# MoE expert loop: low half of the transposed hidden activations formed in PSUM by the tensor engine, with reordered down-projection products and a moved constants tile

A Trainium2 kernel in Tile, reviewed for correctness before it was run.

## The reference

~~~python
import jax, jax.numpy as jnp
from jax import lax
import numpy as np
D_MODEL = 1024
BATCH = 1
SEQ = 256
DEPTH = 2
MLA_HEADS = 6
MLA_NOPE = 64
MLA_ROPE = 32
MLA_V = 64
MLA_Q_RANK = 256
MLA_KV_RANK = 128
ATTN_Q_BLOCK = 128
RET_HEADS = 5
RET_DK = 64
RET_DV = 64
RET_CHUNK = 128
MOBA_HEADS = 5
MOBA_DH = 64
MOBA_BLOCK = 256
MOBA_TOPK = 3
MOBA_Q_CHUNK = 64
ROPE_THETA = 10000.0
LN_EPS = 1e-5
RMS_EPS = 1e-6
D_FF = 2816
N_EXPERTS = 8
TOP_K = 2
D_FF_EXPERT = 3584
DN_ALPHA = (2 * DEPTH) ** 0.25
DN_BETA = (8 * DEPTH) ** -0.25
W_MLA_OUT = MLA_HEADS * MLA_V
W_RET_OUT = RET_HEADS * RET_DV
W_MOBA_OUT = MOBA_HEADS * MOBA_DH
MIX_WIDTH = W_MLA_OUT + W_RET_OUT + W_MOBA_OUT
IN_SIZES = (MLA_Q_RANK, MLA_KV_RANK, MLA_ROPE,
            RET_HEADS * RET_DK, RET_HEADS * RET_DK, RET_HEADS * RET_DV, RET_HEADS * RET_DV,
            MOBA_HEADS * MOBA_DH, MOBA_HEADS * MOBA_DH, MOBA_HEADS * MOBA_DH)
D_IN = sum(IN_SIZES)
N_DENSE = (DEPTH + 1) // 2
N_MOE = DEPTH // 2
kernel_name = "hymba_mla_retnet_moba_deepnorm_moe"
def layer_norm(x, g, b):
    xf = x.astype(jnp.float32)
    mu = jnp.mean(xf, -1, keepdims=True)
    var = jnp.mean(jnp.square(xf - mu), -1, keepdims=True)
    return ((xf - mu) * lax.rsqrt(var + LN_EPS) * g.astype(jnp.float32) + b.astype(jnp.float32)).astype(x.dtype)
def rms_norm(x, g):
    xf = x.astype(jnp.float32)
    y = xf * lax.rsqrt(jnp.mean(jnp.square(xf), -1, keepdims=True) + RMS_EPS)
    return (y * g.astype(jnp.float32)).astype(x.dtype)
def rope_tables(n_pos, dim):
    pos = jnp.arange(n_pos, dtype=jnp.float32)
    inv = ROPE_THETA ** (-jnp.arange(0, dim, 2, dtype=jnp.float32) / dim)
    ang = pos[:, None] * inv[None, :]
    return jnp.cos(ang), jnp.sin(ang)
def apply_rope(x, cos, sin):
    shp = (1, cos.shape[0]) + (1,) * (x.ndim - 3) + (cos.shape[1],)
    c = cos.reshape(shp).astype(x.dtype)
    s = sin.reshape(shp).astype(x.dtype)
    x1, x2 = jnp.split(x, 2, axis=-1)
    return jnp.concatenate([x1 * c - x2 * s, x1 * s + x2 * c], axis=-1)
def mla_attention(c_q, c_kv, k_rope, q_norm_g, kv_norm_g, w_uq, w_ukv, cos, sin):
    B, S, _ = c_q.shape
    H, QB = MLA_HEADS, ATTN_Q_BLOCK
    q = (rms_norm(c_q, q_norm_g) @ w_uq).reshape(B, S, H, MLA_NOPE + MLA_ROPE)
    q_nope = q[..., :MLA_NOPE]
    q_pe = apply_rope(q[..., MLA_NOPE:], cos, sin)
    kv = (rms_norm(c_kv, kv_norm_g) @ w_ukv).reshape(B, S, H, MLA_NOPE + MLA_V)
    k_nope, v = kv[..., :MLA_NOPE], kv[..., MLA_NOPE:]
    k_pe = apply_rope(k_rope, cos, sin)
    scale = (MLA_NOPE + MLA_ROPE) ** -0.5
    nq = S // QB
    qn_blocks = q_nope.reshape(B, nq, QB, H, MLA_NOPE).transpose(1, 0, 2, 3, 4)
    qp_blocks = q_pe.reshape(B, nq, QB, H, MLA_ROPE).transpose(1, 0, 2, 3, 4)
    k_pos = jnp.arange(S)
    def block(args):
        qn, qp, start = args
        s = (jnp.einsum('bqhd,bkhd->bhqk', qn, k_nope)
             + jnp.einsum('bqhd,bkd->bhqk', qp, k_pe)).astype(jnp.float32) * scale
        q_pos = start + jnp.arange(QB)
        s = jnp.where(k_pos[None, :] <= q_pos[:, None], s, -jnp.inf)
        p = jax.nn.softmax(s, axis=-1).astype(v.dtype)
        return jnp.einsum('bhqk,bkhd->bqhd', p, v)
    o = lax.map(block, (qn_blocks, qp_blocks, jnp.arange(nq) * QB))
    return o.transpose(1, 0, 2, 3, 4).reshape(B, S, W_MLA_OUT)
def retention(q, k, v, g, cos, sin):
    B, S, _ = q.shape
    H, C = RET_HEADS, RET_CHUNK
    nc = S // C
    f32 = jnp.float32
    q = apply_rope(q.reshape(B, S, H, RET_DK), cos, sin)
    k = apply_rope(k.reshape(B, S, H, RET_DK), cos, sin) * (RET_DK ** -0.5)
    v = v.reshape(B, S, H, RET_DV)
    log_gamma = jnp.log(1.0 - 2.0 ** (-5.0 - jnp.arange(H, dtype=f32)))
    qc = q.reshape(B, nc, C, H, RET_DK)
    kc = k.reshape(B, nc, C, H, RET_DK)
    vc = v.reshape(B, nc, C, H, RET_DV)
    idx = jnp.arange(C, dtype=f32)
    diff = idx[:, None] - idx[None, :]
    decay_in = jnp.where(diff >= 0, jnp.exp(log_gamma[:, None, None] * jnp.maximum(diff, 0.0)), 0.0)
    intra = jnp.einsum('bnihd,bnjhd->bnhij', qc, kc).astype(f32) * decay_in
    o_intra = jnp.einsum('bnhij,bnjhe->bnihe', intra.astype(v.dtype), vc).astype(f32)
    k_decay = jnp.exp(log_gamma[:, None] * (C - 1.0 - idx))
    kv = jnp.einsum('bnjhd,hj,bnjhe->nbhde', kc.astype(f32), k_decay, vc.astype(f32))
    chunk_decay = jnp.exp(log_gamma * C)[None, :, None, None]
    def step(R, kv_n):
        return R * chunk_decay + kv_n, R
    _, R_prev = lax.scan(step, jnp.zeros((B, H, RET_DK, RET_DV), f32), kv)
    q_decay = jnp.exp(log_gamma[:, None] * (idx + 1.0))
    o_cross = jnp.einsum('bnihd,nbhde,hi->bnihe', qc.astype(f32), R_prev, q_decay)
    o = (o_intra + o_cross).reshape(B, S, H, RET_DV)
    mu = jnp.mean(o, -1, keepdims=True)
    var = jnp.mean(jnp.square(o - mu), -1, keepdims=True)
    o = ((o - mu) * lax.rsqrt(var + RMS_EPS)).reshape(B, S, W_RET_OUT)
    return (jax.nn.silu(g.astype(f32)) * o).astype(q.dtype)
def moba_attention(q, k, v):
    B, S, _ = q.shape
    H, dh, BLK, QC = MOBA_HEADS, MOBA_DH, MOBA_BLOCK, MOBA_Q_CHUNK
    f32 = jnp.float32
    nb = -(-S // BLK)
    Sp = nb * BLK
    pad = Sp - S
    def heads(t):
        t = jnp.pad(t.reshape(B, S, H, dh), ((0, 0), (0, pad), (0, 0), (0, 0)))
        return t.transpose(0, 2, 1, 3)
    q, k, v = heads(q), heads(k), heads(v)
    k_blk = k.reshape(B, H, nb, BLK, dh)
    v_blk = v.reshape(B, H, nb, BLK, dh)
    k_mean = jnp.mean(k_blk.astype(f32), axis=3)
    slopes = 2.0 ** (-8.0 * (jnp.arange(H, dtype=f32) + 1.0) / H)
    n_sel = min(MOBA_TOPK, nb - 1)
    scale = dh ** -0.5
    nqc = Sp // QC
    q_chunks = q.reshape(B, H, nqc, QC, dh).transpose(2, 0, 1, 3, 4)
    bi = jnp.arange(B)[:, None, None, None]
    hi = jnp.arange(H)[None, :, None, None]
    blk_off = jnp.arange(BLK)
    def chunk(args):
        qc, start = args
        blk = start // BLK
        q_pos = start + jnp.arange(QC)
        k_own = lax.dynamic_index_in_dim(k_blk, blk, axis=2, keepdims=False)
        v_own = lax.dynamic_index_in_dim(v_blk, blk, axis=2, keepdims=False)
        own_pos = blk * BLK + blk_off
        s_own = (jnp.einsum('bhqd,bhkd->bhqk', qc, k_own).astype(f32) * scale
                 - slopes[:, None, None] * (q_pos[:, None] - own_pos[None, :]).astype(f32))
        s_own = jnp.where(own_pos[None, :] <= q_pos[:, None], s_own, -jnp.inf)
        if n_sel == 0:
            p = jax.nn.softmax(s_own, axis=-1).astype(v.dtype)
            return jnp.einsum('bhqk,bhkd->bhqd', p, v_own)
        gate = jnp.einsum('bhqd,bhnd->bhqn', qc.astype(f32), k_mean)
        gate = jnp.where(jnp.arange(nb) < blk, gate, -jnp.inf)
        _, sel = lax.top_k(gate, n_sel)
        k_sel = k_blk[bi, hi, sel]
        v_sel = v_blk[bi, hi, sel]
        sel_pos = sel[..., None] * BLK + blk_off
        s_sel = (jnp.einsum('bhqd,bhqnkd->bhqnk', qc, k_sel).astype(f32) * scale
                 - slopes[:, None, None, None] * (q_pos[:, None, None] - sel_pos).astype(f32))
        slot_ok = jnp.arange(n_sel) < blk
        s_sel = jnp.where(slot_ok[:, None], s_sel, -jnp.inf)
        s_all = jnp.concatenate([s_sel.reshape(B, H, QC, n_sel * BLK), s_own], axis=-1)
        p = jax.nn.softmax(s_all, axis=-1).astype(v.dtype)
        p_sel = p[..., :n_sel * BLK].reshape(B, H, QC, n_sel, BLK)
        return (jnp.einsum('bhqnk,bhqnkd->bhqd', p_sel, v_sel)
                + jnp.einsum('bhqk,bhkd->bhqd', p[..., n_sel * BLK:], v_own))
    o = lax.map(chunk, (q_chunks, jnp.arange(nqc) * QC))
    o = o.transpose(1, 0, 3, 2, 4).reshape(B, Sp, W_MOBA_OUT)
    return o[:, :S]
def hybrid_mixer(x, w_in, q_norm_g, kv_norm_g, w_uq, w_ukv, beta_mla, beta_moba, w_o,
                 cos_a, sin_a, cos_b, sin_b):
    h = x @ w_in
    splits = [int(s) for s in np.cumsum(IN_SIZES)[:-1]]
    c_q, c_kv, k_rope, rq, rk, rv, rg, mq, mk, mv = jnp.split(h, splits, axis=-1)
    o_a = rms_norm(mla_attention(c_q, c_kv, k_rope, q_norm_g, kv_norm_g, w_uq, w_ukv, cos_a, sin_a), beta_mla)
    o_b = retention(rq, rk, rv, rg, cos_b, sin_b)
    o_c = rms_norm(moba_attention(mq, mk, mv), beta_moba)
    return jnp.concatenate([o_a, o_b, o_c], axis=-1) @ w_o
def swiglu(x, w_gate, w_up, w_down):
    return (jax.nn.silu(x @ w_gate) * (x @ w_up)) @ w_down
def moe_swiglu(x, w_router, w_gate, w_up, w_down):
    B, S, D = x.shape
    xt = x.reshape(B * S, D)
    logits = (xt @ w_router).astype(jnp.float32)
    top_v, top_i = lax.top_k(logits, TOP_K)
    top_w = jax.nn.softmax(top_v, axis=-1)
    gates = jnp.sum(jax.nn.one_hot(top_i, N_EXPERTS, dtype=jnp.float32) * top_w[..., None], axis=1)
    y = jnp.zeros((B * S, D), jnp.float32)
    for e in range(N_EXPERTS):
        y = y + gates[:, e:e + 1] * swiglu(xt, w_gate[e], w_up[e], w_down[e]).astype(jnp.float32)
    return y.astype(x.dtype).reshape(B, S, D)
def setup_inputs(seed: int = 0) -> dict:
    key = jax.random.key(seed)
    ks = jax.random.split(key, 24)
    f32 = jnp.float32
    nrm = lambda k, shp, s: jax.random.normal(k, shp, f32) * s
    x = jax.random.normal(ks[0], (BATCH, SEQ, D_MODEL), f32)
    col_scale = jnp.concatenate([
        jnp.full((s,), DN_BETA if i in (5, 9) else 1.0, f32) for i, s in enumerate(IN_SIZES)])
    w_in = nrm(ks[1], (DEPTH, D_MODEL, D_IN), D_MODEL ** -0.5) * col_scale
    ukv_scale = jnp.tile(jnp.concatenate([jnp.ones((MLA_NOPE,), f32), jnp.full((MLA_V,), DN_BETA, f32)]), MLA_HEADS)
    return {
        "x": x,
        "ln_emb_g": 1.0 + nrm(ks[2], (D_MODEL,), 0.02),
        "ln_emb_b": nrm(ks[3], (D_MODEL,), 0.02),
        "w_in": w_in,
        "q_norm_g": 1.0 + nrm(ks[4], (DEPTH, MLA_Q_RANK), 0.02),
        "kv_norm_g": 1.0 + nrm(ks[5], (DEPTH, MLA_KV_RANK), 0.02),
        "w_uq": nrm(ks[6], (DEPTH, MLA_Q_RANK, MLA_HEADS * (MLA_NOPE + MLA_ROPE)), MLA_Q_RANK ** -0.5),
        "w_ukv": nrm(ks[7], (DEPTH, MLA_KV_RANK, MLA_HEADS * (MLA_NOPE + MLA_V)), MLA_KV_RANK ** -0.5) * ukv_scale,
        "beta_mla": 1.0 + nrm(ks[8], (DEPTH, W_MLA_OUT), 0.02),
        "beta_moba": 1.0 + nrm(ks[9], (DEPTH, W_MOBA_OUT), 0.02),
        "w_o": nrm(ks[10], (DEPTH, MIX_WIDTH, D_MODEL), MIX_WIDTH ** -0.5 * DN_BETA),
        "ln1_g": 1.0 + nrm(ks[11], (DEPTH, D_MODEL), 0.02),
        "ln1_b": nrm(ks[12], (DEPTH, D_MODEL), 0.02),
        "ffn_w_gate": nrm(ks[13], (N_DENSE, D_MODEL, D_FF), D_MODEL ** -0.5 * DN_BETA),
        "ffn_w_up": nrm(ks[14], (N_DENSE, D_MODEL, D_FF), D_MODEL ** -0.5 * DN_BETA),
        "ffn_w_down": nrm(ks[15], (N_DENSE, D_FF, D_MODEL), D_FF ** -0.5 * DN_BETA),
        "router": nrm(ks[16], (N_MOE, D_MODEL, N_EXPERTS), D_MODEL ** -0.5),
        "exp_w_gate": nrm(ks[17], (N_MOE, N_EXPERTS, D_MODEL, D_FF_EXPERT), D_MODEL ** -0.5 * DN_BETA),
        "exp_w_up": nrm(ks[18], (N_MOE, N_EXPERTS, D_MODEL, D_FF_EXPERT), D_MODEL ** -0.5 * DN_BETA),
        "exp_w_down": nrm(ks[19], (N_MOE, N_EXPERTS, D_FF_EXPERT, D_MODEL), D_FF_EXPERT ** -0.5 * DN_BETA),
        "ln2_g": 1.0 + nrm(ks[20], (DEPTH, D_MODEL), 0.02),
        "ln2_b": nrm(ks[21], (DEPTH, D_MODEL), 0.02),
    }
def reference(x, ln_emb_g, ln_emb_b, w_in, q_norm_g, kv_norm_g, w_uq, w_ukv, beta_mla, beta_moba,
              w_o, ln1_g, ln1_b, ffn_w_gate, ffn_w_up, ffn_w_down, router, exp_w_gate, exp_w_up,
              exp_w_down, ln2_g, ln2_b):
    S = x.shape[1]
    cos_a, sin_a = rope_tables(S, MLA_ROPE)
    cos_b, sin_b = rope_tables(S, RET_DK)
    x = layer_norm(x, ln_emb_g, ln_emb_b)
    for l in range(DEPTH):
        mix = hybrid_mixer(x, w_in[l], q_norm_g[l], kv_norm_g[l], w_uq[l], w_ukv[l],
                           beta_mla[l], beta_moba[l], w_o[l], cos_a, sin_a, cos_b, sin_b)
        x = layer_norm(DN_ALPHA * x + mix, ln1_g[l], ln1_b[l])
        if l % 2 == 0:
            j = l // 2
            f = swiglu(x, ffn_w_gate[j], ffn_w_up[j], ffn_w_down[j])
        else:
            j = l // 2
            f = moe_swiglu(x, router[j], exp_w_gate[j], exp_w_up[j], exp_w_down[j])
        x = layer_norm(DN_ALPHA * x + f, ln2_g[l], ln2_b[l])
    return x
_drawn_inputs = setup_inputs
def setup_inputs(seed=0):
    import zlib
    import numpy as np
    out = dict(_drawn_inputs(seed))
    spreads = {}
    factors = {'q_norm_g': 8.0, 'kv_norm_g': 6.28, 'beta_mla': 8.0, 'beta_moba': 8.0}
    for name, (base, spread) in spreads.items():
        noise = np.random.default_rng([zlib.crc32(name.encode()), seed]).standard_normal(out[name].shape)
        drawn = base * np.exp(spread * noise) if base else spread * noise
        out[name] = __import__('jax').numpy.asarray(drawn.astype(out[name].dtype))
    for name, factor in factors.items():
        out[name] = (out[name] * factor).astype(out[name].dtype)
    return out
~~~

## The kernel before

This version passed the check below.

Parts that the change does not touch are left out, as marked.

~~~python
import math
from contextlib import ExitStack
import numpy as np
import concourse.bass as bass
import concourse.tile as tile
from concourse import mybir
from concourse._compat import with_exitstack
F32 = mybir.dt.float32
F32R = mybir.dt.float32r
BF16 = mybir.dt.bfloat16
AF = mybir.ActivationFunctionType
ALU = mybir.AluOpType
AX = mybir.AxisListType
PS = bass.MemoryType.PSUM
P = 128
D = 1024
S = 256
KD = D // P
DEPTH = 2
HA, HB, HC = 6, 5, 5
NOPE, ROPE, DV = 64, 32, 64
D_FF = 2816
NE = 8
FE = 3584
ALPHA = (2 * DEPTH) ** 0.25
LN_EPS = 1e-5
RMS_EPS = 1e-6
NEG = -1.0e30
SPL = 5
WR = (0, 0, 0, 0, 4)
EARLY = 13
WT = (3, 4)
START = (False, True, False, True)
R1, R2 = (0, 3), (0, 5)
WF = 6
HBUF = 3
NEXT = (False, False, True, False)
R3 = (0, 7)
WS = (8,3)
WL = (2, 2)
FENT = ((0, None, 2), (1, None, SPL))
ORDER = (0, 0, 0, 0, 1, 1, 1, 1, 1, 1, 0, 0, 2)
LAST = (7, 6)
HT_N, CHORE_N = 4, 4
W_A = 416
W_R = 320
GU_CH = D_FF // 256
FM = FE // 512
IN_A = 0
IN_QK = IN_A + 8 * W_A
IN_QK4 = IN_QK + 8 * 512
IN_MV = IN_QK4 + 8 * 128
IN_RQ = IN_MV + 8 * W_R
IN_RK = IN_RQ + 8 * W_R
IN_RV = IN_RK + 8 * W_R
IN_RG = IN_RV + 8 * W_R
IN_ALL = IN_RG + 8 * W_R
C_MA = 0
C_AL = C_MA + 256
C_DE = C_AL + HC * 256
C_CS = C_DE + HB * 256
C_CB = C_CS + 256
C_SB = C_CB + 2 * 64
C_ALL = C_SB + 2 * 64
M_ID = 0
M_IO = M_ID + 128
M_E8 = M_IO + 128
M_ALL = M_E8 + 8
V_Q = 0
V_KV = V_Q + 2 * 2
V_BE = V_KV + 2
V_CA = V_BE + 2 * 8
V_SA = V_CA + 2 * 32
V_ALL = V_SA + 2 * 32
@with_exitstack
def trunk(ctx: ExitStack, tc: tile.TileContext, x, consts, mconsts, vecs, lnrows, w_in, w_uq, w_ukv, w_o,
          ffn_gu, ffn_dn, router, e_gate, e_up, e_down, out):
    nc = tc.nc
    cpool = ctx.enter_context(tc.tile_pool(name="cpool", bufs=1))
    raws = ctx.enter_context(tc.tile_pool(name="raws", bufs=ORDER.count(0)))
    small = ctx.enter_context(tc.tile_pool(name="small", bufs=3))
    acc = ctx.enter_context(tc.tile_pool(name="acc", bufs=4, space=PS))
    wps = ctx.enter_context(tc.tile_pool(name="wps", bufs=4, space=PS))
    def bank(pool, name):
        return pool.tile([P, 512], F32, tag="acc" if pool is acc else "wps", name=name)
    mc = cpool.tile([P, M_ALL], F32, name="mc")
    vec = cpool.tile([P, V_ALL], F32, name="vec")
    mhalf = cpool.tile([P, 8], F32, name="mhalf")
    nc.vector.memset(mhalf, -0.5)
    ident = mc[:, M_ID:M_ID + 128]
    rw = cpool.tile([P, KD, NE], F32, name="rw")
    def load(t, src, eng=None):
        (eng or nc.sync).dma_start(t, src)
        return t
    def chunk(src, n, cut=2048, pools=(raws, raws), parts=1):
        segs = []
        def fetch(pool, tag, a, b, w, **kw):
            t = pool.tile([P, w], F32, tag=tag, name="raw", **kw)
# ... lines 99 to 113 left out
    plan = []
    last = [None, None]
    def after(*ins):
        st = ExitStack()
        for i in ins:
# ... lines 119 to 121 left out
    def split(src, n, lo_eng=None, to=None):
        hi, lo = to or [spl[0].tile([P, 1024], F32R, tag=t, name=t) for t in ("whi", "wlo")]
        ins, eng, late = plan.pop(0) if plan else ((), lo_eng, ())
        with after(*ins):
            last[0] = nc.scalar.copy(hi[:, :n], src)
        with after(*ins, *late):
            last[1] = (eng or nc.vector).tensor_tensor(lo[:, :n], src, hi.bitcast(F32)[:, :n], ALU.subtract)
        return hi, lo
    def hold_splits(*steps):
        plan.clear()
        for ins, eng, n, *late in steps:
            plan.extend([(ins, eng, late)] * n)
    def mm3(o, ahi, alo, bhi, blo, start, stop):
        nc.tensor.matmul(o, ahi, bhi, start=start, stop=False)
        nc.tensor.matmul(o, ahi, blo, start=False, stop=False)
        return nc.tensor.matmul(o, alo, bhi, start=False, stop=stop)
    def transpose(o, src):
        nc.tensor.transpose(o, src, ident)
    def rpow(o, src, n):
        nc.gpsimd.tensor_tensor(o, src, mhalf[:, :n], ALU.pow)
    def ln_half(r, n, s):
        if n == 0:
            nc.gpsimd.tensor_scalar(s[:, 2:3], s[:, 0:1], -1.0 / 512, None, ALU.mult)
        jk = wps.tile([P, 512], F32, tag="wps", name="jk")
        nc.scalar.activation(jk, r[:, n * 512:(n + 1) * 512], AF.Square, bias=s[:, 2:3], accum_out=s[:, 3 + n:4 + n])
    def ln_sum(r, src, ps, s, scale=ALPHA, halves=(0, 1)):
        for n in halves:
            cs = slice(n * 512, (n + 1) * 512)
            nc.vector.scalar_tensor_tensor(r[:, cs], src[:, cs], scale, ps[n], ALU.mult, ALU.add, accum_out=s[:, n:n + 1])
            ln_half(r, n, s)
# ... lines 152 to 158 left out
    def ln_norm(r, s, gb, t, o, pool=False):
# ... lines 160 to 170 left out
        return pw, nm
    def keep_warm(b, rhs, n, lhs=ident):
        for i in range(n):
            nc.tensor.matmul(b[:, 0:256], lhs, rhs[:, 0:256], start=True, stop=True)
# ... lines 175 to 181 left out
    def split_T(pts, tt, xhi, xlo, *wait):
        t_ = slice(tt * P, (tt + 1) * P)
        with after(*wait):
            for q in range(2):
                ks = slice(4 * q, 4 * q + 4)
# ... lines 187 to 190 left out
    def mixer(l, pool, poolb, cst, xhi, xlo, xres, raw, rest):
        qs = [slice(tt * P, (tt + 1) * P) for tt in range(2)]
        def kx(k, tt):
            return xhi[:, k, qs[tt]], xlo[:, k, qs[tt]]
        def proj_tok(off, n, post, kq=2, tt_outer=False, raw=None, rest=None):
            raw = chunk(w_in[l, :, off:off + 8 * n], 8 * n, 4 * n if kq < 3 else 6 * n) if raw is None else raw
            bs = [bank(acc, "pj") for _ in range(2)]
# ... lines 198 to 215 left out
            for tt in range(2):
                post(tt, bs[tt])
        def proj_feat(off, nt, kq, post):
            n = nt * P
            raw = chunk(w_in[l, :, off:off + 8 * n], 8 * n)
# ... lines 221 to 232 left out
        cn = pool.tile([P, 2, 416], F32, tag="cn", name="cn")
        kp = pool.tile([P, 2, 128], F32, tag="kp", name="kp")
        nc.gpsimd.memset(kp, 0.0)
        def post_A(tt, ps):
            ss = small.tile([P, 2], F32, tag="ss", name="ss")
            jk = pool.tile([P, D], BF16, tag="oa", name="jk")
            nc.scalar.activation(jk[:, 0:256], ps[:, 0:256], AF.Square, accum_out=ss[:, 0:1])
            nc.scalar.activation(jk[:, 256:384], ps[:, 256:384], AF.Square, accum_out=ss[:, 1:2])
            ms = small.tile([P, 2], F32, tag="ms", name="ms")
            nc.vector.tensor_scalar(ms[:, 0:1], ss[:, 0:1], 1.0 / 256, RMS_EPS, ALU.mult, ALU.add)
            nc.vector.tensor_scalar(ms[:, 1:2], ss[:, 1:2], 1.0 / 128, RMS_EPS, ALU.mult, ALU.add)
            rs = small.tile([P, 2], F32, tag="rs2", name="rs2")
# ... lines 245 to 249 left out
            t1 = small.tile([P, 32], F32, tag="kr1", name="kr1", bufs=1)
            t2 = small.tile([P, 32], F32, tag="kr2", name="kr2", bufs=1)
# ... lines 252 to 257 left out
        mqk = pool.tile([P, 5, 256], F32, tag="mqk", name="mqk")
        mk4 = pool.tile([64, 256], F32, tag="mk4", name="mk4")
# ... lines 260 to 274 left out
        mv = pool.tile([P, 2, W_R], F32, tag="mv_", name="mv_")
# ... lines 276 to 278 left out
        cT = [pool.tile([P, 3, 256], F32R, tag="cqT" + x, name="cT") for x in "hl"]
# ... lines 280 to 294 left out
        kT = poolb.tile([P, HA, 256], F32, tag="kT", name="kT")
        nc.scalar.copy(kT[64:128, :, :], b2[64:128, 256:512].unsqueeze(1).to_broadcast([64, HA, 256]))
        qT = poolb.tile([P, HA, 256], F32, tag="qT", name="qT")
# ... lines 298 to 313 left out
        va = pool.tile([P, 2, 384], F32, tag="va", name="va")
# ... lines 315 to 326 left out
        def softmax_head(h, qT_, kT_, vt, tab, scale, og):
# ... lines 328 to 330 left out
            sm = pool.tile([P, 384], F32, tag="sm", name="sm", bufs=HBUF)
            pr = pool.tile([P, 384], F32, tag="pr", name="pr", bufs=HBUF)
            mx = small.tile([P, 2], F32, tag="mx", name="mx")
            nb = small.tile([P, 2], F32, tag="nb", name="nb")
            su = small.tile([P, 2], F32, tag="su", name="su")
            ri = small.tile([P, 2], F32, tag="ri", name="ri")
# ... lines 337 to 348 left out
            pT = pool.tile([P, 384], F32, tag="pTs", name="pTs", bufs=HBUF)
# ... lines 350 to 355 left out
        mix = [cpool.tile([P, D], F32, tag="r", name="mix", bufs=2) for _ in range(2)]
        def rms_group(og, W, moff):
            for tt in range(2):
                ov = og[:, tt].rearrange("p h d -> p (h d)")
                ss = small.tile([P, 1], F32, tag="ssg", name="ssg")
                jk = pool.tile([P, 384], F32, tag="sm", name="jk", bufs=HBUF)
                nc.scalar.activation(jk[:, :W], ov, AF.Square, accum_out=ss)
                ms = small.tile([P, 1], F32, tag="msg", name="msg")
                nc.vector.tensor_scalar(ms, ss, 1.0 / W, RMS_EPS, ALU.mult, ALU.add)
                rs = small.tile([P, 1], F32, tag="rsg", name="rsg")
                rpow(rs, ms, 1)
                nc.vector.tensor_scalar_mul(mix[tt][:, moff:moff + W], ov, rs)
        def pair(t, base_q, last):
            def f(h):
                if h == 4:
# ... lines 371 to 376 left out
        rqk = pool.tile([P, 2, 640], F32, tag="uq", name="rqk")
        def rope(tt, ps, off):
# ... lines 379 to 381 left out
            t12 = pool.tile([P, 2, 5, 64], F32, tag="cn", name="rt", bufs=1)
# ... lines 383 to 392 left out
        oc = pool.tile([P, 2, HC, 64], F32, tag="oc", name="oc")
# ... lines 394 to 396 left out
        oa = pool.tile([P, 2, HA, 64], F32, tag="oa", name="oa")
# ... lines 398 to 400 left out
        rT = pool.tile([P, 5, 256], F32, tag="mqk", name="rT")
        rk4 = pool.tile([64, 256], F32, tag="mk4", name="rk4")
# ... lines 403 to 415 left out
        rv = pool.tile([P, 2, W_R], F32, tag="mv_", name="rv")
        proj_tok(IN_RV, W_R, lambda tt, ps: nc.scalar.copy(rv[:, tt, :], ps[:, :W_R]), kq=3)
        rg = pool.tile([P, 2, W_R], F32, tag="cqTh", name="rg")
# ... lines 419 to 422 left out
        ob_ = pool.tile([P, 2, HB, 64], F32, tag="oc", name="ob_")
        gmv = pool.tile([P, 2, HB, 2], F32, tag="gmv", name="gmv")
        for h in range(HB):
# ... lines 426 to 428 left out
            pT = pool.tile([P, 384], F32, tag="pTs", name="pTs", bufs=HBUF)
# ... lines 430 to 433 left out
            for tt in range(2):
                st = small.tile([P, 6], F32, tag="gst", name="gst", bufs=2)
                nc.vector.bn_stats(st, ob_[:, tt, h, :])
                nc.vector.bn_aggr(gmv[:, tt, h, :], st)
        for tt in range(2):
            ve = small.tile([P, 5], F32, tag="gve", name="gve")
            nc.vector.tensor_scalar_add(ve, gmv[:, tt, :, 1], RMS_EPS)
            rs = small.tile([P, 5], F32, tag="grs", name="grs")
# ... lines 442 to 447 left out
    def mixer_out(l, pool, mix, xres):
        qs = [slice(tt * P, (tt + 1) * P) for tt in range(2)]
        mhi = pool.tile([P, KD, S], F32R, tag="qT", name="mhi")
        mlo = pool.tile([P, KD, S], F32R, tag="kT", name="mlo")
        def turn(ks, tt, *wait):
            with after(*wait):
                pt = bank(wps, "mt")
                for j, k in enumerate(ks):
# ... lines 456 to 478 left out
    def residual(ob, xres):
        o = []
        for tt in range(2):
            r = cpool.tile([P, D], F32, tag="r", name="r", bufs=2)
            sums = small.tile([P, 10], F32, tag="sums", name="sums")
# ... lines 484 to 486 left out
    def ffn(pool, xhi, xlo, xres, nxt):
        hts = [[None, None] for _ in range(2)]
        def hh_t(x, j):
            if hts[x][j // 11] is None:
                hts[x][j // 11] = pool.tile([P, 11, S], F32R, tag="h%s%d" % (("hi", "lo")[x], j // 11), name="ht")
            return hts[x][j // 11][:, j % 11, :]
        ob = [[bank(acc, "fo") for _ in range(2)] for _ in range(2)]
        def gu(c):
# ... lines 495 to 507 left out
            for j in range(2):
                sg = pool.tile([P, 256], F32, tag="sg", name="sg", bufs=2)
                nc.scalar.activation(sg, bs[j][:, 0:256], AF.Silu)
                hh = pool.tile([P, 256], F32, tag="hh", name="hh", bufs=2)
                nc.vector.tensor_tensor(hh, bs[j][:, 256:512], sg, ALU.mult)
                nc.scalar.copy(hh_t(0, 2 * c + j), hh)
                nc.vector.tensor_tensor(hh_t(1, 2 * c + j), hh, hh_t(0, 2 * c + j).bitcast(F32), ALU.subtract)
        draw = {}
        def down(js, then=None):
            sp = {}
            for j in js:
                c = j // 4
                if c not in draw:
                    nj = min(4, 22 - 4 * c)
                    draw[c] = chunk(ffn_dn[:, 4096 * c:4096 * c + 1024 * nj], 1024 * nj)
                sp[j] = split(draw[c](j % 4 * D, D), D)
            for tt in range(2):
                t_ = slice(tt * P, (tt + 1) * P)
                for n in range(2):
                    for j in js:
                        cs = slice(n * 512, n * 512 + 512)
                        mm3(ob[tt][n], hh_t(0, j)[:, t_], hh_t(1, j)[:, t_], sp[j][0][:, cs], sp[j][1][:, cs], j == 0, j == 21)
                    if then:
                        then(tt, n)
        for c in range(GU_CH):
            gu(c)
            if c >= 2 and c % 2 == 0:
                for j in range(4 * (c // 2 - 1), 4 * (c // 2)):
                    if j < 18:
                        down([j])
        o = []
        def then(tt, n):
            if n == 0:
                r = cpool.tile([P, D], F32, tag="r", name="r", bufs=2)
                sums = small.tile([P, 10], F32, tag="sums", name="sums")
# ... lines 543 to 550 left out
    def moe(pool, raws2, raws3, r, gb, rw):
# ... lines 552 to 561 left out
        def sm8(name, n=NE, dt=F32):
            return pool.tile([P, 2, n], dt, tag=name, name=name)
        def hh_t():
            return pool.tile([P, 512], F32, tag="hh", name="hh", bufs=2)
        s0, s1, sel, posm, gates = sm8("s0"), sm8("s1"), sm8("sel", NE, BF16), sm8("posm"), sm8("gates")
        v0, v1 = sm8("v0", 1), sm8("v1", 1)
        e8 = mc[:, M_E8:M_E8 + 8]
        lint = pool.tile([P, NE], mybir.dt.int32, tag="lint", name="lint")
        posds = []
        fold = pool.tile([P, P], F32R, tag="fold", name="fold")
        fo = fold.rearrange("p (a b) -> p a b", b=2)
        nc.gpsimd.memset(fold.bitcast(F32), 0.0)
        nc.gpsimd.tensor_copy(fo[:, :, 0], ident.rearrange("p (a b) -> p a b", b=2)[:, :, 1])
        iota = mc[:, M_IO:M_IO + 128]
        uo = pool.tile([P, 512], F32, tag="fl", name="uo")
        ub = uo[:, 256:384].bitcast(BF16)
        utb, onb = ub[:, 0:P], ub[:, P:2 * P]
        nc.gpsimd.memset(onb, 1.0)
        for tt in range(2):
            ln_stats(r[tt][1])
        lgs = []
        for tt in range(2):
            x1 = ya[tt]
            pw, nm = ln_norm(*r[tt], gb, t0[:, tt], x1)
            if tt == 0:
                nc.vector.tensor_tensor(uo[:, 0:P], ident, iota, ALU.mult)
                nc.vector.tensor_reduce(uo[:, P:P + 1], uo[:, 0:P], AX.X, ALU.add)
                nc.vector.tensor_scalar(utb, iota, uo[:, P:P + 1], None, ALU.is_gt)
            lt = bank(acc, "lgp")
            for q in range(2):
# ... lines 592 to 595 left out
                xt = hh_t()
                i1 = nc.scalar.copy(xt, pt)
                for j in range(4):
                    k = 4 * q + j
                    nc.tensor.matmul(lt[0:NE, 0:P], rw[:, k, :], xt[:, j * P:(j + 1) * P], start=(k == 0), stop=(k == 7))
            lts = pool.tile([NE, P], F32, tag=("pm", "pTm")[tt], name="lts")
            nc.vector.tensor_copy(lts, lt[0:NE, 0:P])
            lp = bank(acc, "lp")
            nc.tensor.matmul(lp[:, 0:NE], lts, ident[0:NE, 0:NE], start=True, stop=True)
            lg = pool.tile([P, NE], F32, tag="lg", name="lg", bufs=2)
            ip = nc.vector.tensor_copy(lg, lp[:, 0:NE])
            lgs.append(lg)
        with after(nm):
            for tt in range(2):
                nc.scalar.copy(xth[:, tt, :], ya[tt])
                nc.vector.tensor_tensor(xtl[:, tt, :], ya[tt], xth[:, tt, :].bitcast(F32), ALU.subtract)
        for tt in range(2):
            lg = lgs[tt]
            def top(src, v, nm):
                nc.vector.tensor_reduce(v[:, tt], src, AX.X, ALU.max)
                eq = pool.tile([P, NE], F32, tag=nm + "e", name="eq", bufs=2)
                nc.vector.scalar_tensor_tensor(eq, src, v[:, tt], e8, ALU.is_equal, ALU.mult)
                m = pool.tile([P, 1], F32, tag=nm + "m", name="m", bufs=2)
# ... lines 619 to 622 left out
            l2 = pool.tile([P, NE], F32, tag="l2", name="l2", bufs=2)
# ... lines 624 to 627 left out
        pc = bank(acc, "pc")
        with after(ip):
            keep_warm(pc, ya[0], WR[4])
            nc.tensor.matmul(pc[:, 0:8], utb, sel[:, 0], start=True, stop=False)
            nc.tensor.matmul(pc[:, 8:16], onb, sel[:, 0], start=False, stop=False)
            nc.tensor.matmul(pc[:, 16:24], onb, sel[:, 0], start=False, stop=False)
            nc.tensor.matmul(pc[:, 8:16], utb, sel[:, 1], start=False, stop=False)
            nc.tensor.matmul(pc[:, 16:24], onb, sel[:, 1], start=False, stop=True)
        nc.vector.scalar_tensor_tensor(posm, sel, -1000.0, pc[:, 0:16].rearrange("p (a b) -> p a b", b=8), ALU.mult, ALU.add)
        wk = x3(F32R, "wk", (P, 2048))
        def gather(pr):
            pm = pool.tile([P, 2, 256], F32R, tag="pm", name="pm")
# ... lines 640 to 645 left out
            xgs = [pool.tile([P, KD, P, 2], F32R, tag="xg", name="xg", bufs=3) for j in range(2)]
# ... lines 647 to 669 left out
        def counts():
            cmax = pool.tile([P, 1], F32, tag="cmax", name="cmax")
            nc.vector.tensor_reduce(cmax, pc[:, 16:24], AX.X, ALU.max)
            cint = pool.tile([P, 1], mybir.dt.int32, tag="cint", name="cint")
# ... lines 674 to 692 left out
        def gather2(pr, pm):
            gs = pool.tile([P, 2], F32, tag="gs", name="gs")
            pT = pool.tile([P, 2, 2, P], F32R, tag="pTm", name="pTm")
# ... lines 696 to 701 left out
            def one(j):
                b = bank(acc, "gsb")
                def products():
                    for tt in range(2):
                        nc.tensor.matmul(b[:, 256:264], pmf[:, tt, j * P:(j + 1) * P], gates[:, tt, :], start=(tt == 0), stop=False)
                    for tt in range(2):
                        nc.tensor.matmul(b[:, tt * P:(tt + 1) * P], pmf[:, tt, j * P:(j + 1) * P], ident, start=False, stop=(tt == 1))
                def copies():
                    nc.scalar.copy(gs[:, j:j + 1], b[:, 256 + 2 * pr + j:257 + 2 * pr + j])
                    nc.scalar.copy(pT[:, j, :, :], b[:, 0:256].rearrange("p (a b) -> p a b", b=P))
                return products, copies
            return one
        later = []
        def defer(n, fn):
            if n:
                later.append([n, fn])
# ... lines 718 to 721 left out
        def step():
            points[0] += 1
            if chores and chores[0][0] <= points[0]:
                return chores.pop(0)[1]()
            return (lambda: None), (lambda: None)
        def msplit(raw, o, halves=False, before=None):
            t = [spl[0].tile([P, 2048], F32R, tag=x, name=x) for x in ("whi", "wlo")]
            n = 1024 if halves else 2048
            for c in range(0, 2048, n):
                if before:
                    before((o + c) // 1024)
                split(raw(o + c, n), n, nc.vector, [x[:, c:c + n] for x in t])
                dve[0] = last[1]
                for q in list(later):
                    q[0] -= n // 1024
                    if q[0] <= 0:
                        later.remove(q)
                        with after(last[0], last[1]):
                            q[1]()
            return t
        dve = [None]
        few = [None] * NE
        def load_few(e):
            few[e] = nc.tensor.value_load(lint[0:1, e:e + 1], min_val=0, max_val=64)
        def either(e, heavy, light):
            products, then = step()
            with tc.If(few[e] == 0) as cmp:
                heavy()
                products()
            with cmp.Else():
                light()
                products()
            defer(CHORE_N, then)
        def fold_in(b, fl):
            if fl:
                nc.tensor.matmul(b, fold, fl[0], start=False, stop=True, skip_group_check=True)
        def gate_up(e, m, xg, part=None, mid=None):
            hh = hh_t()
            bs = [bank(wps, "eg") for _ in range(2)]
            dyn = few[e] is not None
            if part:
                part(0)
            fls = [[], []]
            def copy_for_fold(g):
                with after(last[0]):
                    fls[g].append(pool.tile([P, 512], F32R, tag="fl", name="fl"))
                    nc.scalar.copy(fls[g][0], bs[g])
            for g, w in enumerate((e_gate, e_up)):
                raw = mchunk(w[e, m], 2 if g == 1 and (e, m) == LAST else 1)
                sp = []
                def four(q):
                    halves = (e, m) == (0, 0) or g == 1 and (e, m) == LAST
                    sp.append(msplit(raw, q * 2048, halves, (lambda i: i < 3 and part(i + 1)) if part and g == 0 else None))
                def heavy(ks=range(KD)):
                    for k in ks:
                        cs = slice(k % 4 * 512, k % 4 * 512 + 512)
                        mm3(bs[g], xg[:, k, :, 0], xg[:, k, :, 1], sp[k // 4][0][:, cs], sp[k // 4][1][:, cs], k == 0, k == 7)
                def light():
                    for k in range(KD):
                        if g == 1 and k == 6:
                            fold_in(bs[0], fls[0])
                        cs = slice(k % 4 * 512, k % 4 * 512 + 512)
                        x2 = xg[:, k, 0:64, :].rearrange("p a b -> p (a b)")
                        nc.tensor.matmul(bs[g], x2, sp[k // 4][0][:, cs], start=(k == 0), stop=False)
                        nc.tensor.matmul(bs[g], x2, sp[k // 4][1][:, cs], start=False, stop=(k == 7))
                if dyn:
                    four(0)
                    four(1)
                    either(e, heavy, light)
                else:
                    for q in range(2):
                        four(q)
                        heavy(range(4 * q, 4 * q + 4))
                    products, then = step()
                    products()
                    defer(CHORE_N, then)
                if dyn:
                    if g == 0 or (e, m) != LAST:
                        defer(4, lambda g=g: copy_for_fold(g))
                    else:
                        copy_for_fold(g)
                if g == 0:
                    if mid:
                        mid()
                    def silu():
                        with after(last[0]):
                            nc.scalar.activation(hh, bs[0], AF.Silu)
                    defer(7 if dyn else 4, silu)
            def mult():
                with after(dve[0]):
                    return nc.vector.tensor_tensor(hh, bs[1], hh, ALU.mult)
            if e == 0 and m == 0:
                mult()
            elif (e, m) != LAST:
                defer(7 if dyn else 4, mult)
            return hh, (lambda: fold_in(bs[1], fls[1])), mult
        turned = [None]
        def turn(hh, n, o=0):
            b = bank(acc, "ht")
            for j in range(4):
                transpose(b[:, j * P:(j + 1) * P], hh[:, j * P:(j + 1) * P])
            ht = wk[:, o:o + 1024].rearrange("p (a b c) -> p a b c", b=2, c=P)
            def halves():
                bv = b.rearrange("p (a b) -> p a b", b=P)
                with after(last[0]):
                    nc.scalar.copy(ht[:, :, 0], bv)
                with after(dve[0]):
                    turned[0] = nc.vector.tensor_tensor(ht[:, :, 1], bv, ht[:, :, 0].bitcast(F32), ALU.subtract)
            if n:
                defer(n, halves)
            else:
                halves()
            return ht
        def down(e, m, ht, yb, fold_up=None, fe=None, hook=None):
            parts = 2 if e == NE - 1 and m >= FM - 2 else 1
            raw = mchunk(e_down[e, m], parts)
            sp = []
            def order(js):
                jn = [(j, n) for j in js for n in range(2)]
                return sorted(jn, key=lambda x: x[1]) if (e, m) == (NE - 1, FM - 1) else jn
            def heavy(js=range(4)):
                for j, n in order(js):
                    cs = slice(j % 2 * D + n * 512, j % 2 * D + n * 512 + 512)
                    mm3(yb[n], ht[:, j, 0], ht[:, j, 1], sp[j // 2][0][:, cs], sp[j // 2][1][:, cs], m == 0 and j == 0, m == FM - 1 and j == 3)
            def light():
                for j, n in order(range(4)):
                    if (j, n) == (3, 0) and fold_up and fe == e:
                        fold_up()
                    h2 = ht[:, j].rearrange("p a b -> p (a b)")[:, 0:256:2]
                    for i in range(2):
                        nc.tensor.matmul(yb[n], h2, sp[j // 2][i][:, j % 2 * D + n * 512:j % 2 * D + n * 512 + 512],
                                         start=(m == 0 and j == 0 and i == 0), stop=(m == FM - 1 and j == 3 and i == 1))
            if few[e] is not None:
                sp.extend(msplit(raw, q * 2048, parts > 1) for q in range(2))
                either(e, heavy, light)
            else:
                for q in range(2):
                    sp.append(msplit(raw, q * 2048, parts > 1))
                    heavy((2 * q, 2 * q + 1))
                products, then = step()
                products()
                defer(CHORE_N, then)
            if fold_up and fe != e and few[fe] is not None:
                with tc.If(few[fe] != 0):
                    fold_up()
            if hook:
                hook()
        def scaled(n, yb, gs, y):
            nc.scalar.activation(y[0], yb[n], AF.Copy, scale=gs)
            nc.vector.scalar_tensor_tensor(y[1], yb[n], gs, y[0].bitcast(F32), ALU.mult, ALU.subtract)
        def scatter(n, tt, y, pT, last=False):
            b = bank(acc, "sc")
            def products():
                nc.tensor.matmul(b, pT[:, tt, :], y[0], start=True, stop=False)
                nc.tensor.matmul(b, pT[:, tt, :], y[1], start=False, stop=True)
            def add():
                if last:
                    ln_sum(ya[tt], ya[tt], {n: b}, fsums[tt], 1.0, (n,))
                else:
                    cs = slice(n * 512, (n + 1) * 512)
                    nc.vector.tensor_tensor(ya[tt][:, cs], ya[tt][:, cs], b, ALU.add)
            return products, add
        def ln_rows_bc2():
            o = pool.tile([P, 2, D], F32, tag="xg", name="gb", bufs=3)
            rows = pool.tile([1, 2, D], F32, tag="xg", name="row", bufs=3)
            for n in range(2):
                load(rows[:, n], lnrows[8 + n:9 + n, :])
                nc.gpsimd.partition_broadcast(o[:, n], rows[:, n])
            return [o[:, n] for n in range(2)]
        def overflow():
            cnt = nc.values_load(cint[0:1, 0:1], min_val=0, max_val=S)
            with tc.If(cnt > P):
                wf = raws3.tile([P, 2048], F32, tag="raw", name="wf")
                with tc.For_i(0, NE) as e:
                    pc2 = pool.tile([P, 2, 1], F32, tag="pc2", name="pc2")
                    nc.vector.tensor_copy(pc2, posm[:, :, bass.ds(e, 1)])
                    gc2 = pool.tile([P, 2, 1], F32, tag="gc2", name="gc2")
                    nc.vector.tensor_copy(gc2, gates[:, :, bass.ds(e, 1)])
                    nc.vector.tensor_scalar_add(pc2, pc2, -float(P))
                    pmT = pool.tile([P, 2, 2, P], F32, tag="pm", name="pm2")
# ... lines 902 to 904 left out
                    gs = pool.tile([P, 2], F32, tag="gs2", name="gs2")
# ... lines 906 to 961 left out
        fsums = [small.tile([P, 10], F32, tag="sums", name="sums") for _ in range(2)]
        yb = {}
        ht = [None]
        def finish(e, m, ht, fold_up=None, fe=None, hook=None):
# ... lines 966 to 968 left out
            if m == FM - 1:
# ... lines 970 to 978 left out
                else:
                    yt = pool.tile([P, 2, 2, 512], F32R, tag="xg", name="ys", bufs=3)
# ... lines 981 to 994 left out
        def prepare_gather(pr):
# ... lines 996 to 999 left out
            chores.extend((0, lambda i=i: half[pr][3](i // 2, i % 2)) for i in range(1, 8))
        for e in range(NE):
            pr = e // 2
            for m in range(FM):
                if m == 2 and e % 2 == 0:
                    prepare_scatter(pr)
                if m == 2 and e % 2 == 1 and e < NE - 1:
                    prepare_gather(pr + 1)
                def mid():
                    if prev is not None:
                        ht[0] = turn(prev[2], HT_N)
                hh, fold_up, mult = gate_up(e, m, half[pr][1][e % 2], half[0][2] if e == 0 and m == 0 else None, mid)
                if e == 0 and m == 0:
                    cint = counts()
                    weights()
                    for tt in range(2):
                        nc.scalar.activation(ya[tt], ya[tt], AF.Copy, scale=ALPHA)
                if prev is not None:
                    h2 = [ht[0]]
                    def hook():
                        i = mult()
# ... lines 1021 to 1023 left out
                        keep_warm(kw, mc, WL[1])
                        hold_splits(((), None, 2), ((), None, 1, i), ((), None, 1, turned[0]))
                    finish(*prev[:2], ht[0], fold_up, e, hook if (e, m) == LAST else None)
                if m == 3 and e == NE - 1:
                    gb = ln_rows_bc2()
                if m == 3 and e < NE - 1:
                    load_few(e + 1)
                prev = (e, m, hh)
# ... lines 1032 to 1036 left out
        for tt in range(2):
            s, t = st[tt], t1[:, tt]
            ln_stats(s, nc.vector)
            nc.vector.tensor_scalar(s[:, 8:9], s[:, 4:5], 1.0 / D, s[:, 7:8], ALU.mult, ALU.add)
            nc.gpsimd.tensor_tensor(s[:, 9:10], s[:, 8:9], mhalf[:, :1], ALU.pow)
            nc.vector.scalar_tensor_tensor(t, ya[tt], s[:, 5:6], g, ALU.add, ALU.mult)
        for tt in range(2):
            for n in range(2):
                cs = slice(n * 512, (n + 1) * 512)
                nc.vector.scalar_tensor_tensor(ya[tt][:, cs], t1[:, tt][:, cs], st[tt][:, 9:10], b[:, cs], ALU.mult, ALU.add)
        return ya
    x3p = ctx.enter_context(tc.tile_pool(name="x3p", bufs=3))
    def x3(dt, name, shape=(P, KD, S)):
        return x3p.tile(list(shape), dt, tag="x3", name=name)
    def gb_load(i):
        t = x3(F32, "gb", (P, 2, D))
        return [load(t[:, n, :], lnrows[2 * i + n:2 * i + n + 1, :].partition_broadcast(P)) for n in range(2)]
    with tc.tile_pool(name="spl", bufs=SPL, reuse_waits="tile") as spl[0], \
            tc.tile_pool(name="pre", bufs=1, reuse_waits="tile") as pre:
        cst = pre.tile([P, C_ALL], F32, name="cst")
        gb = None
        r = None
        def win_a(l):
            return chunk(w_in[l, :, IN_A:IN_A + 8 * W_A], 8 * W_A, 4 * W_A, parts=2)
        class Enter:
            def __init__(self, gb):
                self.gb, self.xres, self.pts = gb, [], []
            def norm(self, r):
                ln_stats(r[1])
                tt = len(self.xres)
                xr = pre.tile([P, D], F32, tag="xr%d" % tt, name="xr")
                self.xres.append(xr)
                return ln_norm(*r, self.gb, xr, xr)[1]
            def turn(self, warm=0, late=False, wait=()):
                tt = len(self.pts)
                if tt == 0:
                    self.x = x3(F32R, "xhi"), x3(F32R, "xlo")
                with after(*wait):
                    self.pts.append(to_T(self.xres[tt], self.xres[0], warm))
                if not late:
# ... lines 1077 to 1082 left out
        def start(mp):
            z = mp.tile([P, 256], F32, tag="mk4", name="z")
            nc.gpsimd.memset(z, 0.0)
            keep_warm(bank(wps, "kw"), z, WS[0], z[:, 0:P])
            xin = [cpool.tile([P, D], F32, tag="r", name="r", bufs=2) for _ in range(2)]
            load(xin[0], x[0:P, :])
            load(ident, mconsts[:, M_ID:M_ID + 128])
            rows = load(x3(F32, "rows", (P, 2, D))[0:1], lnrows[0:2, :].rearrange("(o a) b -> o a b", o=1))
            load(xin[1], x[P:S, :])
            ones = mp.tile([1, P], F32, tag="ones", name="ones")
            nc.gpsimd.memset(ones, 1.0)
            tg = x3(F32, "gb", (P, 2, D))
            t = [tg[:, n, :] for n in range(2)]
            gb = []
            for i in range(4):
                cs = slice(i % 2 * 512, i % 2 * 512 + 512)
                gb.append(bank(acc, "gbp"))
                nc.tensor.matmul(gb[i], ones, rows[:, i // 2, cs], start=True, stop=True)
                nc.scalar.copy(t[i // 2][:, cs], gb[i])
            raw = win_a(0)
            load(vec, vecs)
            load(rw, router)
            xhi, xlo = x3(F32R, "xhi"), x3(F32R, "xlo")
            xres = []
            def stats(tt):
                st = small.tile([P, 2, 6], F32, tag="xst", name="xst", bufs=2)
                mv = small.tile([P, 4], F32, tag="xmv", name="xmv", bufs=2)
                for n in range(2):
                    nc.vector.bn_stats(st[:, n, :], xin[tt][:, n * 512:(n + 1) * 512])
                nc.vector.bn_aggr(mv[:, 0:2], st)
                nc.gpsimd.tensor_scalar_add(mv[:, 2:3], mv[:, 1:2], LN_EPS)
                rpow(mv[:, 3:4], mv[:, 2:3], 1)
                return mv
            def norm(tt, mv):
                xr = pre.tile([P, D], F32, tag="xr%d" % tt, name="xr")
# ... lines 1118 to 1125 left out
            def second(i):
                xr = pre.tile([P, D], F32, tag="xr1", name="xr")
# ... lines 1128 to 1145 left out
        for l in range(DEPTH):
            with tc.tile_pool(name="mixb%d" % l, bufs=1, reuse_waits="tile") as mpb:
              with tc.tile_pool(name="mix%d" % l, bufs=1, reuse_waits="tile") as mp:
# ... lines 1149 to 1158 left out
            if l == 0:
                with tc.tile_pool(name="ffn", bufs=1, reuse_waits="tile") as fp:
# ... lines 1161 to 1168 left out
    with tc.tile_pool(name="spl2", bufs=3, reuse_waits="tile") as spl[0], \
            tc.tile_pool(name="moe", bufs=1, reuse_waits="tile") as mp, tc.tile_pool(name="raws3", bufs=ORDER.count(2), reuse_waits="tile") as raws3, \
            tc.tile_pool(name="raws2", bufs=ORDER.count(1), reuse_waits="tile") as raws2:
# ... lines 1172 to 1257 left out
def kernel(**inputs):
# ... lines 1259 to 1262 left out
    for name, a in _layout({k: np.asarray(v) for k, v in inputs.items()}).items():
        a = np.ascontiguousarray(a)
        arrays["in_" + name] = a
        args.append(nc.dram_tensor("in_" + name, a.shape, mybir.dt.from_np(a.dtype), kind="ExternalInput").ap())
    args.append(nc.dram_tensor("out_0", (1, S, D), F32, kind="ExternalOutput").ap())
# ... lines 1268 to 1272 left out
~~~

## The change

The change takes the hi/lo split of the transposed hidden activations off VectorE. A matmul against a negated identity (`nid`) adds minus the rounded high half onto the PSUM bank that holds the transposes, and ScalarE then copies the remainder out as the low half. The down projection now issues its high-half products first, so the low half has time to arrive. `vec` moves from the kernel-long pool to `pre`, which frees the space that `nid` takes in the MoE phase.

~~~diff
--- before.py
+++ after.py
@@ -83,9 +83,8 @@
     wps = ctx.enter_context(tc.tile_pool(name="wps", bufs=4, space=PS))
     def bank(pool, name):
         return pool.tile([P, 512], F32, tag="acc" if pool is acc else "wps", name=name)
     mc = cpool.tile([P, M_ALL], F32, name="mc")
-    vec = cpool.tile([P, V_ALL], F32, name="vec")
     mhalf = cpool.tile([P, 8], F32, name="mhalf")
     nc.vector.memset(mhalf, -0.5)
     ident = mc[:, M_ID:M_ID + 128]
     rw = cpool.tile([P, KD, NE], F32, name="rw")
@@ -571,8 +570,10 @@
         fold = pool.tile([P, P], F32R, tag="fold", name="fold")
         fo = fold.rearrange("p (a b) -> p a b", b=2)
         nc.gpsimd.memset(fold.bitcast(F32), 0.0)
         nc.gpsimd.tensor_copy(fo[:, :, 0], ident.rearrange("p (a b) -> p a b", b=2)[:, :, 1])
+        nid = pool.tile([P, P], F32R, tag="nid", name="nid")
+        nc.gpsimd.tensor_scalar(nid, ident, -1.0, None, ALU.mult)
         iota = mc[:, M_IO:M_IO + 128]
         uo = pool.tile([P, 512], F32, tag="fl", name="uo")
         ub = uo[:, 256:384].bitcast(BF16)
         utb, onb = ub[:, 0:P], ub[:, P:2 * P]
@@ -742,15 +743,19 @@
         dve = [None]
         few = [None] * NE
         def load_few(e):
             few[e] = nc.tensor.value_load(lint[0:1, e:e + 1], min_val=0, max_val=64)
-        def either(e, heavy, light):
+        def either(e, heavy, light, off=None):
             products, then = step()
             with tc.If(few[e] == 0) as cmp:
                 heavy()
+                if off:
+                    off()
                 products()
             with cmp.Else():
                 light()
+                if off:
+                    off()
                 products()
             defer(CHORE_N, then)
         def fold_in(b, fl):
             if fl:
@@ -783,16 +788,25 @@
                         cs = slice(k % 4 * 512, k % 4 * 512 + 512)
                         x2 = xg[:, k, 0:64, :].rearrange("p a b -> p (a b)")
                         nc.tensor.matmul(bs[g], x2, sp[k // 4][0][:, cs], start=(k == 0), stop=False)
                         nc.tensor.matmul(bs[g], x2, sp[k // 4][1][:, cs], start=False, stop=(k == 7))
+                off = None
+                if g == 1 and turned[1]:
+                    off, lo_copy = turned[1]
                 if dyn:
                     four(0)
                     four(1)
-                    either(e, heavy, light)
+                    if off:
+                        defer(4, lo_copy)
+                    either(e, heavy, light, off)
                 else:
                     for q in range(2):
                         four(q)
+                        if q and off:
+                            defer(2, lo_copy)
                         heavy(range(4 * q, 4 * q + 4))
+                    if off:
+                        off()
                     products, then = step()
                     products()
                     defer(CHORE_N, then)
                 if dyn:
@@ -814,9 +828,9 @@
                 mult()
             elif (e, m) != LAST:
                 defer(7 if dyn else 4, mult)
             return hh, (lambda: fold_in(bs[1], fls[1])), mult
-        turned = [None]
+        turned = [None, None]
         def turn(hh, n, o=0):
             b = bank(acc, "ht")
             for j in range(4):
                 transpose(b[:, j * P:(j + 1) * P], hh[:, j * P:(j + 1) * P])
@@ -824,12 +838,20 @@
             def halves():
                 bv = b.rearrange("p (a b) -> p a b", b=P)
                 with after(last[0]):
                     nc.scalar.copy(ht[:, :, 0], bv)
+                if n:
+                    return
                 with after(dve[0]):
                     turned[0] = nc.vector.tensor_tensor(ht[:, :, 1], bv, ht[:, :, 0].bitcast(F32), ALU.subtract)
+            def off():
+                nc.tensor.matmul(b, nid, ht[:, :, 0], start=False, stop=True, skip_group_check=True)
+            def lo_copy():
+                with after(last[0]):
+                    nc.scalar.copy(ht[:, :, 1], b.rearrange("p (a b) -> p a b", b=P))
             if n:
                 defer(n, halves)
+                turned[1] = off, lo_copy
             else:
                 halves()
             return ht
         def down(e, m, ht, yb, fold_up=None, fe=None, hook=None):
@@ -839,11 +861,17 @@
             def order(js):
                 jn = [(j, n) for j in js for n in range(2)]
                 return sorted(jn, key=lambda x: x[1]) if (e, m) == (NE - 1, FM - 1) else jn
             def heavy(js=range(4)):
-                for j, n in order(js):
-                    cs = slice(j % 2 * D + n * 512, j % 2 * D + n * 512 + 512)
-                    mm3(yb[n], ht[:, j, 0], ht[:, j, 1], sp[j // 2][0][:, cs], sp[j // 2][1][:, cs], m == 0 and j == 0, m == FM - 1 and j == 3)
+                last_one = (e, m) == (NE - 1, FM - 1)
+                for n in range(2) if last_one else (None,):
+                    for q in sorted({j // 2 for j in js}):
+                        jn = [(j, x) for j in js if j // 2 == q for x in ((n,) if last_one else range(2))]
+                        for p, (a, i) in enumerate(((0, 0), (0, 1), (1, 0))):
+                            for j, x in jn:
+                                cs = slice(j % 2 * D + x * 512, j % 2 * D + x * 512 + 512)
+                                nc.tensor.matmul(yb[x], ht[:, j, a], sp[q][i][:, cs], start=(m == 0 and j == 0 and p == 0),
+                                                 stop=(m == FM - 1 and j == 3 and p == 2))
             def light():
                 for j, n in order(range(4)):
                     if (j, n) == (3, 0) and fold_up and fe == e:
                         fold_up()
@@ -1053,8 +1081,9 @@
         return [load(t[:, n, :], lnrows[2 * i + n:2 * i + n + 1, :].partition_broadcast(P)) for n in range(2)]
     with tc.tile_pool(name="spl", bufs=SPL, reuse_waits="tile") as spl[0], \
             tc.tile_pool(name="pre", bufs=1, reuse_waits="tile") as pre:
         cst = pre.tile([P, C_ALL], F32, name="cst")
+        vec = pre.tile([P, V_ALL], F32, name="vec")
         gb = None
         r = None
         def win_a(l):
             return chunk(w_in[l, :, IN_A:IN_A + 8 * W_A], 8 * W_A, 4 * W_A, parts=2)
~~~

## The check

The check is the build for the chip, then a run in the instruction-level simulator with its race detector on. The run must end, and the outputs must be finite and agree with the reference within bounds. The ways it can end:

A. it passes
B. a data race: two accesses to the same memory (SBUF, PSUM or DRAM) that nothing orders, a PSUM bank conflict among them
C. a semaphore race: a wait that different increments can meet, or an increment or clear that is not ordered with a wait and can change what the wait sees
D. deadlock or hang: instructions wait on each other for ever, whether the build finds the cycle, the simulator stops, or the run times out
E. NaN or inf turns up in an output or on the way
F. wrong values: finite, but they differ from the reference by more than the check allows
G. a read of memory that was never written or still holds another tile's data, or an access out of bounds
H. the build refuses the kernel: no space, an operand or instruction that the hardware rules do not allow, or a check of the builder such as low-precision accumulation
I. the chip stops the program with an error

## The review, before the run

**Least trusted: what `off()` accumulates onto.** `turn` fills one bank with four calls of `transpose(b[:, j * P:(j + 1) * P], ...)`. Then `off` runs `nc.tensor.matmul(b, nid, ht[:, :, 0], start=False, stop=True, skip_group_check=True)` over all 512 columns. That gives `hh - hi` only where the written bit is set.

The Trainium skill's PSUM page says a start-flagged write clears the bits of the whole 2 KiB bank in the quadrants it touches, then sets only its own columns. It also describes four transposes packed in one bank, each carrying the start flag, as safe only because nothing accumulates afterwards. `nc.tensor.transpose(o, src, ident)` passes no flag, so each call is presumably its own started group.

- After j=0, bits 0:128 are set.
- After j=1, only 128:256 are set, and so on.
- After j=3, only 384:512 are set.

`off` therefore overwrites columns 0:384 with `-hi` and subtracts properly only in 384:512. `lo_copy` stores `-hi` as the low half for j=0..2. The heavy path then computes `hi*whi + hi*wlo - hi*whi`, leaving only `hi*wlo`. Three quarters of each affected 512-feature chunk nearly vanishes, with finite numbers and no error.

Older code avoids this. `pc` and `gather2.one` start once per bank and use plain matmuls with `start=False` for the other columns. `fold_in` lands on a bank whose 512 columns one group wrote. The final turn (`n` = 0) still subtracts on VectorE and is right.

**Second doubtful place: deferral at the expert 0 to 1 boundary.** At e=1, m=0, `few[1]` is already loaded, so the dynamic path does `defer(4, lo_copy)`. The down that follows belongs to prev=(0, 6). If `few[0]` stays None, as the visible code suggests, that down runs `msplit` (2 units) and then `heavy((0, 1))`. `lo_copy` still has 2 units left, so `ht[:, j, 1]` is read with the previous chunk's low half. The size is only that of the rounding residue, in one chunk, so alone it might fit the bounds.

**Other timing.**
- Non-dynamic: `halves` needs 4 units and fires at the end of `four(1)`, before `off`. `defer(2, lo_copy)` fires in down's first `msplit`. Safe.
- Dynamic to dynamic: `lo_copy` fires after both down splits, before `either`. Safe.
- (0, 0): `turned[1]` is None, so there is no `off`. Safe.
- LAST: half splits still total 4 units, and `turned[0]` is still set by the immediate turn, assuming the hidden hook lines use it so.

**Ordering.** Reads and writes of `b` and `wk` are all on tracked tiles. `off` stands in both branches of `either`. No race or semaphore problem seen.

**Slots.** `acc` has 4 banks. At the g=1 `either` the holders are two `yb`, `b` held longer, and one chore bank: 4. The earlier chore's `then` fires by the end of the g=1 splits, so its bank is free. No deadlock found.

**Down reorder.** `start` falls on j=0, p=0 for each bank, which is the first write there. `stop` falls on j=3, p=2. The `last_one` order keeps n outermost. Safe.

**Space.** `vec` is 150 floats, 600 bytes. `nid` is 512 bytes. The early phase's total is unchanged and the MoE phase shrinks slightly.

**`vec` lifetime.** It is assigned before any call that closes over it. It holds norm, beta and rope data used in the mixers, inside `pre`. Safe on visible lines.

**`nid`.** Values are -1 and -0, exact in float32r, and GpSimd already writes float32r into `fold`. The 3-D moving operand into a 2-D output is a small build risk.

**Numerics.** With the bits set, hh minus hi would be exact in fp32. The formula is sound and the bank's bit state is not.

Chances: A 18, B 2, C 1, D 3, E 1, F 70, G 2, H 3, I 0.

Forecast: F

## The result

The version gave wrong values.

~~~text
output 0 (1, 256, 1024): relative error 3.049e-02 (under 2e-2 is asked for); farthest at (0, 153, 159): -1.1789989471435547 for -1.0334603786468506
~~~

## Why

**The fault.** The change treats a bank filled by four separate transposes as a finished sum that one more matmul can add to. `turn` fills `b` with `transpose(b[:, j * P:(j + 1) * P], hh[:, j * P:(j + 1) * P])` for j = 0..3. Later `off` issues `nc.tensor.matmul(b, nid, ht[:, :, 0], start=False, stop=True, skip_group_check=True)` over all 512 columns.

The PSUM page of the Trainium skill says that a start-flagged write clears the written bits of the whole 2 KiB bank, then sets only its own columns. The printed `transpose` call passes no flag. Banks of `acc` are reused after full-width groups such as `scatter`, and the version before was right, so each transpose must overwrite rather than add. A start on every call explains that.

After j = 3, only columns 384:512 have their bits set. `off` then does two things:
- In columns 384:512 it adds, which leaves `hh - hi`, as intended.
- In columns 0:384 it overwrites, which leaves `-hi`.

`lo_copy` stores this as `ht[:, :, 1]`. In `heavy`, blocks j = 0..2 give `hi*whi + hi*wlo - hi*whi`, which is only `hi*wlo`. In `light` the high and low rows carry opposite values, so they should cancel where the two are summed; that sum is in lines left out.

**The size.** There are 8 × 7 = 56 chunks. Every chunk but (7, 6) is turned through `mid` with `HT_N`, so the lost share of the hidden features is about 55/56 × 3/4 = 0.74.

`DN_BETA` is 0.5, so gate and up have spread near 0.5 and their SwiGLU product near 0.134. One expert's output is then near 0.067, and the gated sum of two near 0.050. It is added to `ALPHA` times a unit-spread row, 1.414. The lost part is about 0.050/1.415 × √0.74 ≈ 0.030. The tool reports 3.049e-02. If all four blocks were lost, the same estimate gives about 0.035.

The farthest element is off by about 0.146, nearly five times that spread, which is plausible for the worst of 262,144 elements.

**Repair (not run).** Make the four transposes one group, the way `gather2` and `pc` already do. In `turn`, replace the `transpose` call by
`nc.tensor.matmul(b[:, j * P:(j + 1) * P], hh[:, j * P:(j + 1) * P], ident, start=(j == 0), stop=(j == 3))`.
The first call clears the bank. The others find clear bits, overwrite and set them. `off` then finds all 512 bits set and subtracts everywhere. This should cure the arithmetic. Putting back the VectorE subtraction for every turn, with `off` and `lo_copy` taken out, should cure it too.

**A second, small fault.** On the first trip of expert 1, `defer(4, lo_copy)` is followed by the down projection of (0, 6). If `few[0]` is None, `heavy((0, 1))` runs after only two units and reads the previous chunk's low half. With a correct low half this is only rounding residue. `defer(2, lo_copy)` in the dynamic branch would close it (not run).

**Not involved.** The move of `vec`, the `off` parameter of `either` and the exact values of `nid` do not explain the loss. The new product order in `heavy` changes only the order of addition.

**Not settled.** The flag inside `nc.tensor.transpose` is not printed, and no run isolates parts of the change. How the tool defines relative error is not printed; the estimate takes it as error norm over reference norm.

## On a chip

Yes, by the skill's PSUM page: on trn2 a start-flagged write clears the bits of the whole bank in its quadrants, an fp32 transpose sets the bits of its own outputs, and the next unflagged matmul overwrites where bits are clear. The chip would give the same kind of wrong numbers and raise no error. This rests on that page, on the code, and on each `transpose` carrying a start flag, which is inferred and not printed; no chip run is shown.

## The review in hindsight

The review named the fault and the letter. The deciding step was tracing the written bits call by call, "After j=3, only 384:512 are set", and then carrying the overwritten `-hi` into the three products of `heavy`.

Two gaps remain. It said each transpose is "presumably its own started group" and left it there. Bank reuse would have firmed this up: `scatter` writes all 512 columns of `acc` banks, so unflagged transposes would have added to old data in the version that passed.

It also said that three quarters of each chunk "nearly vanishes" without working out how large that is at the output. The expert output is only about 3.5 percent of `ALPHA` times the residual row, so even this large loss ends near 3e-2, not far above the 2e-2 limit. That sum was possible from `setup_inputs` and the rest of the reference. It would have shown that the forecast of F was less safe than the word "vanishes" suggests; the 2e-2 limit itself was printed only with the result.

The paragraph worked out only the heavy path; the light path should lose the same blocks, by a sum in lines left out. The expert 0 to 1 boundary was rightly kept apart as a small error.

## What to carry to other kernels

When a matmul with `start=False` is added to a bank, list every earlier start-flagged write to that bank and quadrant, transposes included; only columns that the tensor engine wrote in the last such write or after it can accumulate. Transposes packed into one bank that each clear its bits can read back correctly and still leave part of the bank where a later matmul overwrites; check which columns' bits are set before adding. `skip_group_check=True` did not make this add right. Size a suspected loss against the residual it joins, because a large loss in a small branch can end close to the bound.
